# A change to a kernel

A Trainium2 kernel in raw Bass. Each change is traced through the code before it is run; then its result is given, and at the end why.

## The inputs

From the reference program:

~~~python
D_MODEL = 1024
BATCH = 1
SEQ = 512
DEPTH = 2
HEAD_DIM = 64
ROPE_THETA = 10000.0
Q_BLOCK = 128
A_HEADS = 8
A_KV_HEADS = 2
A_WINDOW = 128
B_HEADS = 4
IDX_HEADS = 4
IDX_DIM = 64
IDX_TOPK_MAX = 256
IDX_W_SCALE = (IDX_HEADS * IDX_DIM) ** -0.5
C_HEADS = 4
C_NOPE = 64
C_ROPE = 32
C_V = 64
C_Q_RANK = 256
C_KV_RANK = 128
A_Q = A_HEADS * HEAD_DIM
A_KV = A_KV_HEADS * HEAD_DIM
B_Q = B_HEADS * HEAD_DIM
B_KV = HEAD_DIM
IDX_Q = IDX_HEADS * IDX_DIM
IN_SPLITS = (A_Q, A_KV, A_KV, B_Q, B_KV, B_KV, IDX_Q, IDX_DIM, IDX_HEADS, C_Q_RANK, C_KV_RANK, C_ROPE)
IN_COLS = A_Q + 2 * A_KV + B_Q + 2 * B_KV + IDX_Q + IDX_DIM + IDX_HEADS + C_Q_RANK + C_KV_RANK + C_ROPE
MIX_WIDTH = A_HEADS * HEAD_DIM + B_HEADS * HEAD_DIM + C_HEADS * C_V
N_EXPERTS = 16
N_GROUPS = 4
EXPERTS_PER_GROUP = N_EXPERTS // N_GROUPS
TOP_K = 2
D_EXPERT = 256
DEEPNORM_ALPHA = (2 * DEPTH) ** 0.25
DEEPNORM_BETA = (8 * DEPTH) ** -0.25
LN_EPS = 1e-5
RMS_EPS = 1e-6
N_A_LAYERS = DEPTH // 2
def setup_inputs(seed=0):
    out = dict(first_inputs(seed))
    for name, value in second_inputs(seed + 1).items():
        if name != "x":
            out[name + "_2"] = value
    return out
def setup_inputs(seed=0):
    import zlib
    import numpy as np
    out = dict(_drawn_inputs(seed))
    spreads = {}
    factors = {'attn_sinks': 6.903, 'c_q_norm_g': 8.0, 'c_kv_norm_g': 8.0}
    for name, (base, spread) in spreads.items():
        noise = np.random.default_rng([zlib.crc32(name.encode()), seed]).standard_normal(out[name].shape)
        drawn = base * np.exp(spread * noise) if base else spread * noise
        out[name] = __import__('jax').numpy.asarray(drawn.astype(out[name].dtype))
    for name, factor in factors.items():
        out[name] = (out[name] * factor).astype(out[name].dtype)
    return out
~~~

## The kernel

This version passes the check below. Parts that the changes do not touch are left out, as marked.

~~~python
from contextlib import ExitStack
import numpy as np
import concourse.bass as bass
from concourse import mybir
F32, F32R, I32 = mybir.dt.float32, mybir.dt.float32r, mybir.dt.int32
ALU = mybir.AluOpType
ACT = mybir.ActivationFunctionType
AX = mybir.AxisListType
P, T, D, L = 128, 512, 1024, 2
KD = D // P
NT = T // P
HD = 64
# ... lines 13 to 15 left out
E, TOKG = 16, 4
# ... lines 17 to 41 left out
def build_program(nc, a, out):
    keys_dram = [nc.dram_tensor(f"keys_scratch_{n}", (P, KD * T), F32R, kind="Internal").ap() for n in ("hi", "lo")]
    with ExitStack() as ctx:
        cursor = [(nc.sbuf_base + 63) // 64 * 64]
        def sb(name, shape, dt=F32):
            size = int(np.prod(shape[1:])) * 4
            t = nc.alloc_sbuf_tensor_at(name, shape, dt, offset=cursor[0])
            cursor[0] += (size + 31) // 32 * 32
            assert cursor[0] <= nc.sbuf_usable_end, name
            return t
# ... lines 52 to 57 left out
        xs_hi = sb("xs_hi", [P, KD, T], F32R)
        at_xs_lo = cursor[0]
        xs_lo = sb("xs_lo", [P, KD, T], F32R)
# ... lines 61 to 69 left out
        rstd = sb("rstd", [P, T])
# ... lines 71 to 78 left out
        col = sb("attn_cols", [P, 4, 8])
        region0 = cursor[0]
        tabs, tabc = sb("rope_tab", [P, 2, T]), sb("rope_tab_c", [P, T])
# ... lines 82 to 88 stand in the diff
        region1 = cursor[0]
        heads = sb("heads", [P, N_ROPE, T])
        cfeat = sb("c_feat", [P, 3, T])
# ... lines 92 to 119 left out
        rt, pairs = sb("router_work", [P, 8, 64]), sb("router_pairs", [P, 2, 256])
# ... lines 121 to 157 left out
        gt2 = over(at_sums, "gates_by_slot", [E, SLOTS])
        gates_t = over(at_rstd, "logits", [E, T])
# ... lines 160 to 178 left out
        g_hi, g_lo = (over(at_rot, f"gates_{n}", [P, NT * E], F32R, at) for n, at in (("hi", 2048), ("lo", 2304)))
# ... lines 180 to 182 left out
        FOUR_LO = [w2_lo[:, 0, :], w2_lo[:, 1, :], w_lo[:, 0, 0:W_FULL], w_lo[:, 1, 0:W_FULL]]
        FOUR_BANKS = (0, 1, 5, 6, 7, 4)
        AHEAD = [[F_SIZE[FIRST[q][0]] for q in range(4)], [W_FULL] * 4]
# ... lines 186 to 191 stand in the diff
        w_landed = [sem(f"w_landed{s}") for s in range(RING)]
        w_hi_done = sem("w_hi_done")
        w_split = sem("w_split")
        acc_full = sem("acc_full")
        acc_free = [sem(f"acc_free{b}") for b in range(RING)]
        consts_made = sem("consts_made")
# ... lines 198 to 204 stand in the diff
        act_copied, heads_ready, qc_ready = sem("act_copied"), sem("heads_ready"), sem("qc_ready")
        kr_ready, kr_copied = sem("kr_ready"), sem("kr_copied")
        c_tile, c_hi_done, c_ready = sem("c_tile"), sem("c_hi_done"), sem("c_ready")
# ... lines 208 to 210 left out
        s_full, masked, p_exp, p_norm = sem("s_full"), sem("masked"), sem("p_exp"), sem("p_norm")
        pt_full, pt_copied = sem("pt_full"), sem("pt_copied")
# ... lines 213 to 220 stand in the diff
        group_ready, rank_full, sel_ready = sem("group_ready"), sem("rank_full"), sem("sel_ready")
        xt_full, xt_hi_done, xt_split = sem("x_rows_full"), sem("x_rows_hi_done"), sem("x_rows_split")
        xg_full, xg_by_act, xg_by_dve = sem("x_slots_full"), sem("x_slots_by_act"), sem("x_slots_by_dve")
        g_hi_done, g_split = sem("gates_hi_done"), sem("gates_split")
# ... lines 225 to 291 left out
        def norm_tile(m):
            return (tmp, rot)[m // 2 % 2][:, m % 2, :]
# ... lines 294 to 307 left out
        def hold(eng, sem_, value):
            eng.wait_ge(sem_, value)
            eng.sem_inc(waited, 1)
        block = ctx.enter_context(nc.Block())
        @block.sync
        def _(sp):
# ... lines 314 to 316 left out
            for s in range(2):
                half = slice(s * KD // 2, (s + 1) * KD // 2)
                sp.dma_start(x[:, half, :].rearrange("p k t -> p (k t)"),
                             a["xT"][:, half.start * T:half.stop * T]).then_inc(x_landed[s], 16)
                load(0, s, W_FULL, a["w_in"][4 + FIRST[s][1]])
            for dst, src in ((flat(tabs), a["tab"]), *((t[32 * q:32 * q + 32, :], a["tabc"][r:r + 32, :]) for t, r in ((tabc, 0), (sinc, 32)) for q in range(4)),
                             (mask_a[:, :], a["mask_a"]), (mask_c[:, :], a["mask_c"]), (tri[:, :], a["tri"]),
                             (ident[:, :], a["ident"]), (wr[:, :], a["w_router"]),
# ... lines 325 to 430 left out
        def _(pool):
# ... lines 432 to 436 left out
            def add_up(n0, values=None):
# ... lines 438 to 443 left out
                if values is not None:
                    nc.gpsimd.tensor_tensor(sum1[:, :], sum1[:, :], values[:, KD - 2, :], ALU.add).then_inc(sum_done, 1)
            for l in range(L):
# ... lines 447 to 472 left out
                for st in range(STEPS):
                    pool.wait_ge(dn_hi, 2 * (l * STEPS + st) + 2)
                    nc.gpsimd.tensor_tensor(m_lo[5][:, :], dn_stage[1][:, :], m_hi[5][:, :].bitcast(F32), ALU.subtract).then_inc(dn_lo_pool, 1)
# ... lines 476 to 499 left out
        def _(pe):
            def three(o, lh, ll, rh, rl_, start, stop):
                pe.matmul(o, lh, rh, start=start, stop=False)
                pe.matmul(o, lh, rl_, start=False, stop=False)
                return pe.matmul(o, ll, rh, start=False, stop=stop)
# ... lines 505 to 507 left out
            def first_tile(fill, outs):
                pe.wait_ge(xs_hi_done, 8 * fill + 1)
# ... lines 510 to 512 left out
                pe.wait_ge(xs_ready, 8 * fill + 1)
                for o, hi, _ in outs:
                    pe.matmul(o, hi, xs_lo[:, 0, :], start=False, stop=False)
            def first_pair(jp, ap, fill, banks, meanwhile=None):
                for s in range(2):
                    begin(jp, s, ap, s)
                for k in range(KD):
# ... lines 520 to 524 left out
                    pe.wait_ge(xs_ready, 8 * fill + k + 1)
# ... lines 526 to 530 left out
            def first_four(jp, ap, fill, M3=P, meanwhile=None):
# ... lines 532 to 534 left out
                for k in range(KD):
# ... lines 536 to 541 left out
                    pe.wait_ge(xs_ready, 8 * fill + k + 1)
# ... lines 543 to 548 left out
            def job(jp, s, ap, b, hi, lo, K=KD, M=P, waits=None, before=None, order=None, bank=None):
# ... lines 550 to 571 left out
            def layer_sums(n, n0):
# ... lines 573 to 576 left out
                if n % 2 == 0:
                    pe.wait_ge(sum_done, n + 1)
# ... lines 579 to 585 left out
                if n % 2:
                    pe.wait_ge(sum_done, n + 1)
# ... lines 588 to 590 left out
            def spread_mean(n, b):
                pe.wait_ge(mean_ready, n + 1)
# ... lines 593 to 595 left out
                last.then_inc(mean_out, 1)
# ... lines 597 to 619 left out
            def centred(m, b):
                pe.matmul(ps[:, b, :], ident[:, :], x[:, m, :], start=True, stop=False)
                for q in range(NT):
                    last = pe.matmul(ps[:, b, q * P:q * P + P], small[:, 8 + q:9 + q].to_broadcast([P, P]), ident[:, :],
                                     start=False, stop=q == NT - 1)
                last.then_inc(mean_out, 1)
# ... lines 626 to 721 left out
            def moe(l, c):
# ... lines 723 to 736 left out
                last.then_inc(xt_full, 1)
                for k in range(KD):
# ... lines 739 to 744 left out
                    for i, t in [(i, t) for t in range(NT) for i in range(4)] if k == 0 else [(i, t) for i in range(4) for t in range(NT)]:
                        if k == 0 and i == 0:
                            pe.wait_ge(sel_ready, l * NT + t + 1)
                        s0, n, half = parts_x[i]
# ... lines 749 to 752 left out
                pe.wait_ge(g_split, l + 1)
# ... lines 754 to 782 left out
                def down(st):
# ... lines 784 to 787 left out
                    for i in range(2):
                        pe.wait_ge((dn_lo, dn_lo_pool)[i], st0 + st + 1)
                        for f in range(2):
                            at = slice(f * P, f * P + P)
                            last = three(ps[:, 4 + 2 * (tile % 2) + i, :], ht_hi[:, st % 2, at], ht_lo[:, st % 2, at],
# ... lines 793 to 807 left out
                def back(m, tiles):
                    for i in tiles:
                        if i == NTILES - 1:
                            pe.wait_ge(ys_split, (l + 1) * NTILES)
                        for half in (xg_hi, xg_lo):
                            last = pe.matmul(ps[:, m % 2, :], half[:, i, m * P:m * P + P], selt[:, i, :],
                                             start=i == 0 and half is xg_hi, stop=i == NTILES - 1 and half is xg_lo)
# ... lines 815 to 829 left out
            for l in range(L):
# ... lines 831 to 843 left out
                if l == 0:
                    for s in range(2):
                        job(j, s, c, s, xs_hi, xs_lo, waits=(xs_ready, 0))
                else:
                    first_four(j, c, 2 * l, M3=68)
                for i in range(2 if l == 0 else 4, 17):
                    late = {2: 2, 3: 2}.get(i // 2, 0) if l > 0 else 0
                    job(j + i // 2, i % 2, c + i // 2 - late, i % 2, xs_hi, xs_lo, M={"kr": 64, "vb": 68}.get(FIRST[i][0], P),
# ... lines 852 to 867 left out
                for i in range(4):
                    for k in range(2):
# ... lines 870 to 872 left out
                        last = three(ps[:, UP_BANKS[i], :], w_hi[:, 1, m:m + P], w_lo[:, 1, m:m + P],
# ... lines 874 to 876 left out
                for i in range(2):
# ... lines 878 to 880 left out
                    three(ps[:, UP_BANKS[4 + i], :], w_hi[:, 1, m:m + P], w_lo[:, 1, m:m + P],
                          cs_hi[:, 2, :], cs_lo[:, 2, :], True, True).then_inc(acc_full, 1)
                for i in range(2):
# ... lines 884 to 887 left out
                    for t in (2 * i, 2 * i + 1):
                        last = three(ps[:, UP_BANKS[6 + i], 256 * (t % 2):256 * (t % 2) + 256],
# ... lines 890 to 903 left out
                with_stats(l * 16, lambda m: job(j + 9 + m // 2, m % 2, c + 12 + (m + 1) // 2, 1 - m % 2, xs_hi, xs_lo,
# ... lines 905 to 907 left out
                spread_mean(2 * l, CENTRE)
                centred(0, 4)
# ... lines 910 to 942 stand in the diff
                spread(3 * l + 2, [RB])
                keep_clock(3)
            def first_jobs(name, j, c, hi=xs_hi, lo=xs_lo):
                if name in PAIRED:
                    first_pair(j, c, FILL[name], PAIRED[name], lambda: norm_sums(SQ[name]))
                    spread(NORM[name], [RB])
                    for s in range(2):
                        job(j + 1, s, c, s, hi, lo)
# ... lines 951 to 953 left out
                for s in range(2):
                    job(j + 2, s, c, s, hi, lo, bank=FOUR_BANKS[4 + s])
                for s in range(2):
                    job(j + 3, s, c + 1, s, hi, lo)
            def dense(name):
                j, c, n = JS[name], AS[name], int(name[3])
                first_jobs(name, j, c)
                for g in range(2):
                    with pe.Fori(4 - 4 * g, GK) as i:
                        for s in range(2):
                            job(j + 15 * g + i, s, c + 15 * g + i, s, xs_hi, xs_lo)
                    h_tiles = (h_ready, n * 22 + g * GK)
# ... lines 966 to 977 left out
            def pooling():
                j, c = JS["pool"], AS["pool"]
                first_jobs("pool", j, c)
                with pe.Fori(2, 4) as i:
                    for s in range(2):
                        job(j + i, s, c + i, s, xs_hi, xs_lo)
# ... lines 984 to 987 left out
                with_stats(SQ["pool_out"], lambda m: job(j + 8 + m // 2, m % 2, c + 8 + m // 2, m % 2, xs_hi, xs_lo,
                                                         waits=(xs_ready, FILL["pool_out"] * 8) if m == 0 else None))
# ... lines 990 to 993 left out
            def dilated():
                j, c = JS["dilated"], AS["dilated"]
                def two_pairs(p2):
                    n_rope, n_unit, n_v = L * N_ROPE + p2 * 12, L * UNITS + p2 * 16, p2 * 6
                    for e in range(2):
# ... lines 999 to 1001 left out
                        for i in range(6):
                            hi, lo = (xs_hi, xs_lo) if i < 3 else (ks_hi, ks_lo)
# ... lines 1004 to 1009 left out
                            elif p2 + e > 0 or i > 1:
                                job(jp + i // 2, i % 2, cp + i // 2 - late, i % 2, hi, lo)
# ... lines 1012 to 1039 left out
        def _(act):
            copy = lambda o, i: nc.scalar.activation(o, i, ACT.Copy)
            def split(jp, s, n, free_at=None):
# ... lines 1043 to 1045 left out
                copy(w_hi[:, s, 0:n], stage[:, s, 0:n]).then_inc(w_hi_done, 1)
            def split_first(jp, q, n=W_FULL, free_at=None):
# ... lines 1048 to 1050 left out
                copy(FOUR_HI[q][:, 0:n], stage[:, q % 2, 0:n]).then_inc(w_hi_done, 1)
# ... lines 1052 to 1054 left out
            def take_x(name):
                for m in range(KD):
                    act.wait_ge(x_new, X_NEW[name] + m + 1)
                    t, hi = x[:, m, :], xs_hi[:, m, :]
                    if name == "dilated":
                        t, hi = by_class(t), by_class(hi, True)
                    nc.scalar.activation(hi, t, ACT.Identity, scale=ngain[:, GAIN[name], m:m + 1]).then_inc(xs_hi_done, 1)
                    if name == "ffn3" and m == 0:
                        split_first(JS[name], 3, W_FULL, 2 * AS[name])
                    square(SQ[name] + m, m % 2, x[:, m:m + 1, :])
# ... lines 1065 to 1071 stand in the diff
            def last_layer_norm():
                f = 2 * L
                for m in range(KD):
                    act.wait_ge(tile_ready, 8 * f + m + 1)
                    nc.scalar.activation(x[:, m, :], norm_tile(m), ACT.Identity, bias=lng[:, 3, m:m + 1], scale=lng[:, 2, m:m + 1])
                    nc.scalar.activation(xs_hi[:, m, :], norm_tile(m), ACT.Identity, bias=lng_f[:, 1, m:m + 1],
                                         scale=lng_f[:, 0, m:m + 1]).then_inc(xs_hi_done, 1)
                    act.drain()
                    square(SQ["ffn0"] + m, m % 2, x[:, m:m + 1, :])
            def rotate(c2, b, bank):
                act.wait_ge(acc_full, c2 + 1)
                for h in range(4):
                    last = copy(rot[32 * h:32 * h + 32, b, :], ps[32 * (h ^ 1):32 * (h ^ 1) + 32, bank, :])
                last.then_inc(rot_ready, 1)
            def attend(l):
# ... lines 1087 to 1101 left out
                for n in range(N + 6):
                    if n + 2 < N:
                        exps(n + 2)
                    if n < N:
# ... lines 1106 to 1109 left out
                        copy(probt[:, n % 2, 0:W], ps[:, 4 + n % 2, 0:W]).then_inc(pt_copied, 1)
                    if n - 4 in LAST:
                        B = LAST.index(n - 4)
# ... lines 1113 to 1115 left out
                        copy(xs_hi[:, ba["tiles"], ba["at"]:ba["at"] + P],
                             ps[:, 6 + B % 2, 0:nt * P].rearrange("p (a n) -> p a n", n=P)).then_inc(ot_hi_done, 1)
            def attend_wide(U, c0, hi_of):
# ... lines 1119 to 1125 left out
                def turned(n):
# ... lines 1127 to 1129 left out
                    copy(dprobt[n % 4], turned_bank[:, 0:768]).then_inc(pt_copied, 1)
                exps(0)
                exps(1)
                for p in range(N + 1):
# ... lines 1134 to 1137 left out
                    if p >= 1:
                        act.wait_ge(o_full, o0 + p)
                        copy(hi_of(U[2 * p - 2]), wide_out(p - 1)).then_inc(o_hi_done, 1)
# ... lines 1141 to 1152 left out
            def down_squares(n0, j1, c1, n_w, after, Y=y):
# ... lines 1154 to 1165 left out
                elif after in PAIRED:
# ... lines 1167 to 1170 left out
                elif after == "ffn3":
# ... lines 1172 to 1180 left out
                    split_first(j1 + 3, 2, W_FULL, m6)
                    last_square(1)
                    split_first(j1 + 3, 3, W_FULL, m7)
# ... lines 1184 to 1191 stand in the diff
                def hi(st, u):
                    if u < 4:
                        q = 2 * st + u // 2
                        b = GU_BUFFER[q]
                        act.wait_ge(gu_landed[b], 16 * (l * GU_USES[b] + GU_TURN[q] + 1))
                    else:
                        act.wait_ge(dn_landed[u - 4], 16 * (st0 + st + 1))
                    if st > 0 and u < 4:
                        act.wait_ge(gu_used, gu0 + 4 * (st - 1) + u + 1)
                    if st > 0 and u >= 4:
                        act.wait_ge(dn_used, 2 * (st0 + st - 1) + u - 3)
                    copy(parts(m_hi[u]), staged(st, u)).then_inc(gu_hi if u < 4 else dn_hi, 1)
                def silu(st):
                    act.wait_ge(gu_used, gu0 + 4 * st + 4)
# ... lines 1206 to 1215 stand in the diff
                    act.wait_ge(xg_full, 4 * (l * KD + k) + 1)
# ... lines 1217 to 1222 stand in the diff
                copy(gt2[:, T:SLOTS], ps[0:E, 1, 0:SLOTS - T]).then_inc(gt_copied, 1)
                act.wait_ge(row_full, l + 1)
# ... lines 1225 to 1233 stand in the diff
                    if st + 2 < STEPS:
                        hi(st + 2, 0)
                        hi(st + 2, 1)
                    if st + 2 < STEPS:
                        hi(st + 2, 2)
                    if st + 1 < STEPS:
                        silu(st + 1)
                    if st + 2 < STEPS:
                        hi(st + 2, 3)
                    if st + 1 < STEPS:
                        hi(st + 1, 4)
                        hi(st + 1, 5)
                    if st % 4 == 3:
# ... lines 1247 to 1249 left out
                        copy(xg_hi[:, tile, :], ps[:, b:b + 2, :].rearrange("p b t -> p (b t)")).then_inc(ys_hi_done, 1)
            for m in range(KD):
                if m % 4 == 0:
                    act.wait_ge(x_landed[m // 4], 16)
                copy(xs_hi[:, m, :], x[:, m, :]).then_inc(xs_hi_done, 1)
# ... lines 1255 to 1261 stand in the diff
                def index_relu(n):
                    qt, h = IX[n]
# ... lines 1264 to 1268 left out
                for i in range(17):
# ... lines 1270 to 1276 left out
                    elif i == 15:
                        act.wait_ge(w_landed[1], 16 * (j + 8) + 16)
                        act.wait_ge(acc_full, 2 * c + 16)
                        for to, of in zip(up_pieces(w_hi, True), up_pieces(stage, False)):
                            last = copy(to, of)
                        last.then_inc(w_hi_done, 1)
                    elif i < 15:
# ... lines 1284 to 1288 left out
                    elif kind == "c":
                        act.wait_ge(acc_full, 2 * c + i + 1)
                        copy(cfeat[:, n, :], ps[:, bank, :]).then_inc(c_copied, 1)
                        act.drain().then_inc(acc_free[i % 2], 1)
                    elif kind in ("va", "vb"):
                        N = P if kind == "va" else 68
                        act.wait_ge(acc_full, 2 * c + i + 1)
                        copy(rot[0:N, i % 2, :], ps[0:N, bank, :]).then_inc(v_evacuated, 1)
                        act.drain().then_inc(acc_free[i % 2], 1)
                    for at, m, N, o, turned in ((4, 0, 68, vb, 6), (9, 1, P, va, 5)):
                        if i == at:
                            act.wait_ge(v_turned, 2 * l + m + 1)
                            copy(flat(o), ps[:, turned, 0:NT * N]).then_inc(act_copied, 1)
# ... lines 1302 to 1304 left out
                    if i == 14:
                        for n in range(3):
                            act.wait_ge(c_tile, 3 * l + n + 1)
                            copy(cs_hi[:, n, :], cfeat[:, n, :]).then_inc(c_hi_done, 1)
                for i in range(4):
# ... lines 1310 to 1313 left out
                    copy(to[0:64, h, :], ps[0:64, bank, :]).then_inc(act_copied, 1)
                    copy(to[0:64, h + 1, :], ps[64:128, bank, :]).then_inc(act_copied, 1)
                    act.drain().then_inc(acc_free[(i + 1) % 2], 1)
                for i in range(2):
                    act.wait_ge(acc_full, 2 * c + 24 + i)
                    copy(vc[:, 2 * i:2 * i + 2, :].rearrange("p a b -> p (a b)"), ps[:, UP_BANKS[6 + i], :]).then_inc(act_copied, 1)
# ... lines 1320 to 1329 left out
                copy(gates_t[:, :], ps[0:E, 1, :]).then_inc(logits_copied, 1)
                act.drain().then_inc(acc_free[1], 1)
                act.wait_ge(logits_full, l + 1)
                nc.scalar.activation(rt[:, 1, :], ps[:, STAT, 0:NT * E], ACT.Tanh, scale=0.5).then_inc(r_tanh, 1)
# ... lines 1334 to 1344 left out
            def dense(name, after):
# ... lines 1346 to 1353 left out
                for g in range(2):
                    jg, c_g, n_g = j + 15 * g, c + 15 * g, 22 * n + GK * g
                    i0 = 2 - 2 * g
                    if name == "ffn2" and g == 0:
                        for ms in KEY_TILES:
                            silu_pair(jg + i0, c_g + i0, n_g + i0, W_FULL, W_FULL)
                            for m in ms:
                                act.wait_ge(hk_ready, m + 1)
                                copy(by_class(key_place(m)[0], True), by_class(y[:, m, :])).then_inc(hk_hi_done, 1)
# ... lines 1363 to 1383 left out
            for m in range(8):
# ... lines 1385 to 1388 left out
                copy(po_hi[:, m, :], tmp[:, m % 2, :]).then_inc(k_hi_done, 1)
            for m in range(8):
# ... lines 1391 to 1393 left out
                nc.scalar.activation(xs_hi[:, m, :], ps[:, m % 2, :], ACT.Identity, scale=pgain[:, m:m + 1]).then_inc(xs_hi_done, 1)
# ... lines 1395 to 1402 left out
            for p2 in range(2):
                for e in range(2):
# ... lines 1405 to 1412 left out
                    for i in range(7 if e == 0 else 0):
                        if i < 6:
                            act.wait_ge(acc_full, 2 * cp + 7 + i)
                            copy(rot[:, i % 2, :], ps[:, i % 2, :]).then_inc(v_evacuated, 1)
                            act.drain().then_inc(acc_free[i % 2], 1)
                            split(jp + 4 + i // 2, i % 2, W_FULL, 2 * cp + 7 + i)
                        if i >= 1:
                            act.wait_ge(v_turned, 2 * L + p2 * 6 + i)
                            copy(dv[:, :, P * (i - 1):P * i],
# ... lines 1422 to 1427 left out
        def _(v):
            V = nc.vector
            tt, ts, stt = V.tensor_tensor, V.tensor_scalar, V.scalar_tensor_tensor
            def split(jp, s, n):
                v.wait_ge(w_hi_done, 2 * jp + s + 1)
                tt(w_lo[:, s, 0:n], stage[:, s, 0:n], w_hi[:, s, 0:n].bitcast(F32), ALU.subtract).then_inc(w_split, 1)
            def split_first(jp, q, n=W_FULL):
                v.wait_ge(w_hi_done, 2 * jp + q + 1)
                tt(FOUR_LO[q][:, 0:n], stage[:, q % 2, 0:n], FOUR_HI[q][:, 0:n].bitcast(F32), ALU.subtract).then_inc(w_split, 1)
            def norm_columns(n, kind, n0):
# ... lines 1438 to 1443 left out
                if kind == "ln":
                    ts(mean, ps[:, STAT, 4:8], -1.0 / D, None, ALU.mult)
                    v.drain().then_inc(mean_ready, 1)
                    tt(t[:, 0:4], mean, mean, ALU.mult)
                    v.drain()
                    stt(var[:, 0:4], ps[:, STAT, 0:4], 1.0 / D, t[:, 0:4], ALU.mult, ALU.subtract)
                    v.drain()
                    ts(var[:, 0:4], var[:, 0:4], LN_EPS, None, ALU.add)
                elif kind == "rms":
# ... lines 1453 to 1479 left out
            def low_part(name, m):
                v.wait_ge(xs_hi_done, 8 * FILL[name] + m + 1)
                t, hi, lo = x[:, m, :], xs_hi[:, m, :].bitcast(F32), xs_lo[:, m, :]
                if name == "dilated":
# ... lines 1484 to 1510 stand in the diff
                norm(n, "ln", n0, meanwhile=centre)
                lag = 2
                for i in range(KD + lag):
                    if i < KD:
                        tt(norm_tile(i), src[:, i, :], ps[:, RB, :], ALU.mult).then_inc(tile_ready, 1)
                    if 1 <= i < KD - 1:
                        tt(src[:, i + 1, :], src[:, i + 1, :], ps[:, MB, :], ALU.add)
                    if i >= lag:
# ... lines 1519 to 1521 left out
                        else:
                            v.wait_ge(xs_hi_done, 8 * f + m + 1)
                            tt(xs_lo[:, m, :], x[:, m, :], xs_hi[:, m, :].bitcast(F32), ALU.subtract).then_inc(xs_ready, 1)
# ... lines 1525 to 1538 left out
            def attend(l, rounds):
# ... lines 1540 to 1545 left out
                def mask_scores(n):
# ... lines 1547 to 1554 left out
                    if un["last"] and BA[un["B"]]["sinks"]:
                        s_ = un["B"] % 2
                        v.drain()
                        tt(sink_e[:, s_, :], nmax[:, s_, :], nsink[:, :], ALU.subtract).then_inc(sink_in, 1)
# ... lines 1559 to 1580 left out
                def low(B):
# ... lines 1582 to 1585 left out
                    tt(xs_lo[:, at[0], at[1]], ps[:, 6 + B % 2, 0:nt * P].rearrange("p (a n) -> p a n", n=P),
                       xs_hi[:, at[0], at[1]].bitcast(F32), ALU.subtract).then_inc(ot_split, 1)
                for n in range(2):
                    mask_scores(n)
                for n in range(N + 8):
                    if n + 2 < N:
                        mask_scores(n + 2)
                    if n - 3 in LAST:
                        normalise(LAST.index(n - 3))
                    if n in ROUND_UNITS:
                        top_round(rounds[ROUND_UNITS.index(n)])
                    elif n == 47:
# ... lines 1598 to 1601 left out
                    elif n == 57:
# ... lines 1603 to 1605 left out
                    if n - 6 in LAST:
                        low(LAST.index(n - 6))
            def attend_wide(U, c0, hi_of, lo_of):
# ... lines 1609 to 1625 left out
                for p in range(N + 1):
# ... lines 1627 to 1633 left out
                    if p >= 1:
                        un = U[2 * (p - 1)]
                        v.wait_ge(o_hi_done, d0 // 2 + p)
                        tt(lo_of(un), wide_out(p - 1), hi_of(un).bitcast(F32), ALU.subtract).then_inc(o_split, 1)
# ... lines 1638 to 1644 left out
            def out_tiles(j1, c1, n_w, after, Y, add, tile=None):
# ... lines 1646 to 1658 left out
                elif after == "ffn3":
# ... lines 1660 to 1667 left out
            def router(l):
                v4 = lambda i: rt[:, i, :].rearrange("p (g e) -> p g e", e=TOKG)
                scores, biased, rank, chosen = rt[:, 2, :], rt[:, 3, :], rt[:, 4, :], rt[:, 5, :]
                gh = pairs[:, 0, 64:84]
                ts(scores, rt[:, 1, :], 0.5, 0.5, ALU.mult, ALU.add)
                v.drain()
                tt(biased.rearrange("p (t e) -> p t e", e=E), scores.rearrange("p (t e) -> p t e", e=E),
                   rbias[:, :].unsqueeze(1).to_broadcast([P, NT, E]), ALU.add)
# ... lines 1676 to 1692 left out
                tt(rt[:, 6, :], biased, chosen, ALU.mult)
                v.drain()
                gsum, grank = rt[:, 7, 0:16], rt[:, 7, 16:32]
# ... lines 1696 to 1708 left out
                tt(rt[:, 6, :], scores, chosen, ALU.mult)
                v.drain()
                total, inv = rt[:, 7, 32:36], rt[:, 7, 36:40]
                V.tensor_reduce(total, rt[:, 6, :].rearrange("p (t e) -> p t e", e=E), AX.X, ALU.add)
# ... lines 1713 to 1715 left out
                tt(rt[:, 0, :].rearrange("p (t e) -> p t e", e=E), rt[:, 6, :].rearrange("p (t e) -> p t e", e=E),
                   inv.unsqueeze(2).to_broadcast([P, NT, E]), ALU.mult).then_inc(gates_ready, 1)
            def row_low(l, half, t):
                at = slice(half * T, half * T + T)
                v.wait_ge(xt_hi_done, (2 * l + half) * NT + t + 1)
                tt(xt_lo[:, t, at], ps[:, 4 + t, :], xt_hi[:, t, at].bitcast(F32), ALU.subtract).then_inc(xt_split, 1)
            def slots_of(l, gh):
# ... lines 1723 to 1725 left out
                slot = rt[:, 7, 40:44]
# ... lines 1727 to 1760 left out
            def experts(l):
                gu0, st0 = l * 4 * STEPS, l * STEPS
                gate = rt[:, 4, 0:4 * NTILES]
                def lo(st, u):
                    if u < 4:
                        v.wait_ge(gu_hi, gu0 + 4 * st + u + 1)
                    else:
                        v.wait_ge(dn_hi, 2 * (st0 + st) + 1)
                    tt(parts(m_lo[u]), staged(st, u), parts(m_hi[u]).bitcast(F32), ALU.subtract)\
                        .then_inc(gu_lo if u < 4 else dn_lo, 1)
                def hidden_slot(st):
# ... lines 1772 to 1781 stand in the diff
                    v.wait_ge(xg_full, 4 * (l * KD + k) + 2)
# ... lines 1783 to 1797 stand in the diff
                        .then_inc(ht_split, 1)
                    if st + 2 < STEPS:
                        lo(st + 2, 0)
                        lo(st + 2, 1)
                    if st + 2 < STEPS:
                        lo(st + 2, 2)
                    if st + 1 < STEPS:
                        hidden_slot(st + 1)
                    if st + 2 < STEPS:
                        lo(st + 2, 3)
                    if st + 1 < STEPS:
                        lo(st + 1, 4)
# ... lines 1810 to 1813 left out
                    if st % 4 == 3:
# ... lines 1815 to 1817 left out
                        tt(xg_lo[:, tile, :], ps[:, b:b + 2, :].rearrange("p b t -> p (b t)"), xg_hi[:, tile, :].bitcast(F32),
                           ALU.subtract).then_inc(ys_split, 1)
            def scale_gate(ap, bank=0):
                v.wait_ge(acc_full, 2 * ap + 1)
                tt(tmp[:, 0, :], ps[:, bank, :], rstd[:, :], ALU.mult).then_inc(acc_free[0], 1)
                v.drain().then_inc(gate_scaled, 1)
            def hidden(ap, n, k, bank=1):
                v.drain()
                v.wait_ge(acc_full, 2 * ap + 2)
                tt(hh[:, :], ps[:, bank, :], rstd[:, :], ALU.mult).then_inc(acc_free[1], 1)
# ... lines 1828 to 1834 left out
                tt(hs_lo[:, bass.ds(k, 1), :], h3, hs_hi[:, bass.ds(k, 1), :].bitcast(F32), ALU.subtract).then_inc(h_ready, 1)
            v.sem_inc(w_split, RING)
            for b in range(RING):
                v.sem_inc(acc_free[b], 1)
            v.sem_inc(place_free, 1)
            v.sem_inc(sq_used, 2)
            v.sem_inc(tile_ready, KD)
            for m in range(KD):
                v.wait_ge(xs_hi_done, m + 1)
                tt(xs_lo[:, m, :], x[:, m, :], xs_hi[:, m, :].bitcast(F32), ALU.subtract).then_inc(xs_ready, 1)
# ... lines 1845 to 1852 stand in the diff
                j, c = l * JL, l * AL
                v.wait_ge(layer_landed, l * 48 + 48)
# ... lines 1855 to 1876 left out
                for i in range(17):
# ... lines 1878 to 1884 left out
                    elif kind == "c":
                        v.wait_ge(c_copied, 3 * l + n + 1)
# ... lines 1887 to 1892 left out
                    elif kind == "kr":
# ... lines 1894 to 1906 left out
                    if i == 14:
                        for n in range(3):
                            v.wait_ge(c_hi_done, 3 * l + n + 1)
                            tt(cs_lo[:, n, :], cfeat[:, n, :], cs_hi[:, n, :].bitcast(F32), ALU.subtract).then_inc(c_ready, 1)
# ... lines 1911 to 1937 left out
                v.wait_ge(r_tanh, l + 1)
# ... lines 1939 to 1947 left out
            def statistics(name):
# ... lines 1949 to 1952 left out
                V.tensor_copy(rstd[:, :], ps[:, RB, :])
# ... lines 1954 to 2059 left out
            def keys_input(ms):
                for m in ms:
                    stt(y[:, m, :], x[:, m, :], ngain[:, GAIN["keys"], m:m + 1], rstd[:, :], ALU.mult, ALU.mult).then_inc(hk_ready, 1)
                for m in ms:
                    v.wait_ge(hk_hi_done, m + 1)
                    hi, lo = key_place(m)
                    tt(by_class(lo, True), by_class(y[:, m, :]), by_class(hi, True).bitcast(F32), ALU.subtract).then_inc(hk_split, 1)
# ... lines 2067 to 2073 left out
            def pooled_low(m):
                v.wait_ge(k_hi_done, m + 1)
                tt(po_lo[:, m, :], tmp[:, m % 2, :], po_hi[:, m, :].bitcast(F32), ALU.subtract).then_inc(k_ready, 1)
            for m in range(KD):
# ... lines 2078 to 2082 left out
                tt(u0[:, 16:16 + T], ps[:, PAIRED["pool"][m] if m < 2 else m % 2, :], rstd[:, :], ALU.mult).then_inc(acc_free[m % 2], 1)
# ... lines 2084 to 2097 left out
                tt(t[:, 0:16], t[:, 0:16], u0[:, 16:32], ALU.subtract).then_inc(c_tile, 1)
            pooled_low(KD - 1)
            for m in range(KD):
                split(j + 5 + m // 2, m % 2, 2 * P if m < 6 else W_FULL)
                v.wait_ge(xs_hi_done, 8 * FILL["pool_out"] + m + 1)
                stt(xs_lo[:, m, :], ps[:, m % 2, :], pgain[:, m:m + 1], xs_hi[:, m, :].bitcast(F32), ALU.mult, ALU.subtract)\
                    .then_inc(xs_ready, 1)
# ... lines 2105 to 2177 left out
def lay_out(i):
# ... lines 2179 to 2182 left out
    for l in range(L):
# ... lines 2184 to 2196 left out
        rows = [wo[64 * h:64 * h + 64] for t in range(4) for h in (t, 4 + t)]
# ... lines 2198 to 2240 left out
~~~

## The check

Each version is built for the chip and then run in the instruction-level simulator with its race detector on. The run must end, and the outputs must be finite and agree with the reference within bounds. A version can fail by a data race, a semaphore race, a deadlock, NaN or inf, wrong values, a read of memory that it has not written, or a refusal by the build. The simulator fills memory that was never written with NaN and refuses most reads of bytes that still belong to an earlier tile.

## Change 1, to the kernel above

~~~diff
--- before.py
+++ after.py
@@ -82,7 +82,6 @@
         mask_a, mask_c = sb("mask_a", [P, 2 * P]), sb("mask_c", [P, T])
         tri = sb("ties", [P, 16])
         wr = sb("w_router", [P, KD * E])
-        wr_hi, wr_lo = sb("w_router_hi", [P, KD * E], F32R), sb("w_router_lo", [P, KD * E], F32R)
         rbias = sb("router_bias", [P, E])
         nsink, cg, lng = sb("neg_sinks", [P, 8]), sb("c_gain", [P, 3]), sb("ln_gain", [P, 4, KD])
         lng_f = sb("ln_gain_next", [P, 2, KD])
@@ -186,6 +185,7 @@
         ps = ctx.enter_context(nc.psum_tensor("ps", [P, 8, T], F32))
         STAT, RB, MB, CENTRE = 2, 3, 4, 0
         UP_BANKS = (5, 6, 7, 3, 4, 1, 0, 5)
+        MEANS = 5
         sem = lambda name: ctx.enter_context(nc.semaphore(name))
         const_landed, layer_landed, late_landed = sem("const_landed"), sem("layer_landed"), sem("late_landed")
         mask_landed = sem("mask_landed")
@@ -198,7 +198,7 @@
         tile_ready, xs_hi_done, xs_ready = sem("tile_ready"), sem("xs_hi_done"), sem("xs_ready")
         sq_ready, sq_used = sem("squares_ready"), sem("squares_used")
         mean_out = sem("mean_taken_out")
-        sum_done, mean_ready, routed = sem("sum_of_values_done"), sem("mean_ready"), sem("tile_routed")
+        sum_done, mean_ready = sem("sum_of_values_done"), sem("mean_ready")
         x_new, x_landed = sem("x_new"), [sem(f"x_landed{s}") for s in range(2)]
         stat_in, stat_full, rstd_ready, rb_full = sem("stat_in"), sem("stat_full"), sem("rstd_ready"), sem("rb_full")
         rot_ready = sem("rot_ready")
@@ -213,8 +213,8 @@
         o_full, o_hi_done, o_split = sem("o_full"), sem("o_hi_done"), sem("o_split")
         sink_in, sink_done, rows_ready = sem("sink_in"), sem("sink_done"), sem("rows_ready")
         ot_full, ot_hi_done, ot_split = sem("o_turned_full"), sem("o_turned_hi_done"), sem("o_turned_split")
-        h_ready, c_copied, wr_hi_done = sem("h_ready"), sem("c_copied"), sem("w_router_hi")
-        wr_ready, r_tanh, gates_ready = sem("w_router_ready"), sem("router_tanh"), sem("gates_ready")
+        h_ready, c_copied = sem("h_ready"), sem("c_copied")
+        r_tanh, gates_ready = sem("router_tanh"), sem("gates_ready")
         gu_landed = [sem(f"gate_up_landed{i}") for i in range(3)]
         dn_landed = [sem(f"down_landed{i}") for i in range(2)]
         dc_made, gid_ready = sem("dispatch_consts_made"), sem("group_of_tile_ready")
@@ -910,33 +910,23 @@
                 spread(3 * l + 1, [RB])
                 centred(2, 5)
                 centred(4, 6)
-                centred(5, 7)
                 def rows(k):
                     for t in range(NT):
                         last = pe.transpose(ps[:, 4 + t, (k % 4) * P:(k % 4) * P + P], x[:, k, t * P:t * P + P], ident[:, :])
                     return last
-                pe.wait_ge(wr_ready, 1)
                 pe.wait_ge(acc_free[1], c + 17)
                 for k in range(KD):
-                    if k < 2:
-                        pe.wait_ge(tile_ready, 8 * (2 * l + 1) + 2 * k + 1)
-                        centred(6 + k, 4 + k)
-                    pe.wait_ge(xs_ready, l * 16 + 8 + k + 1)
-                    last = three(ps[0:E, 1, :], wr_hi[:, k * E:k * E + E], wr_lo[:, k * E:k * E + E],
-                                 xs_hi[:, k, :], xs_lo[:, k, :], k == 0, k == KD - 1)
-                    if k < KD - 1:
-                        last.then_inc(routed, 1)
-                    if k == KD - 2:
-                        pe.wait_ge(tile_ready, 8 * (2 * l + 1) + KD)
-                        rows(0)
-                        rows(1)
+                    pe.wait_ge(xs_hi_done, l * 16 + 8 + k + 1)
+                    last = pe.matmul(ps[0:E, 1, :], wr[:, k * E:k * E + E], x[:, k, :], start=k == 0, stop=k == KD - 1)
                 last.then_inc(acc_full, 1)
-                rows(2)
-                rows(3).then_inc(xt_full, 1)
+                rows(0)
                 hold(pe, logits_copied, l + 1)
                 for t in range(NT):
                     last = pe.transpose(ps[:, STAT, t * E:t * E + E], gates_t[:, t * P:t * P + P], ident[0:E, 0:E])
                 last.then_inc(logits_full, 1)
+                for k in range(1, 4):
+                    last = rows(k)
+                last.then_inc(xt_full, 1)
                 moe(l, c)
                 spread_mean(2 * l + 1, MB)
                 keep_clock(1)
@@ -1065,7 +1055,7 @@
             def layer_norm(f, g):
                 for m in range(KD):
                     act.wait_ge(tile_ready, 8 * f + m + 1)
-                    for o in (x[:, m, :], xs_hi[:, m, :]):
+                    for o in (x[:, m, :], xs_hi[:, m, :]) if f % 2 == 0 else (x[:, m, :],):
                         last = nc.scalar.activation(o, norm_tile(m), ACT.Identity, bias=lng[:, g + 1, m:m + 1],
                                                     scale=lng[:, g, m:m + 1])
                     last.then_inc(xs_hi_done, 1)
@@ -1184,8 +1174,6 @@
             def rows_high(l, half):
                 act.wait_ge(xt_full, 2 * l + half + 1)
                 for t in range(NT):
-                    if half == 0 and t in (0, 3):
-                        act.wait_ge(routed, l * (KD - 1) + (1 if t == 0 else KD - 1))
                     copy(xt_hi[:, t, half * T:half * T + T], ps[:, 4 + t, :]).then_inc(xt_hi_done, 1)
             def moe(l):
                 gu0, st0 = l * 4 * STEPS, l * STEPS
@@ -1206,10 +1194,6 @@
                     nc.scalar.activation(sg_slot[:, st % 2, :].rearrange("p (f n) -> p f n", f=2), gate_or_up(st, 0), ACT.Silu).then_inc(silu_done, 1)
                 act.preload_act_table(ACT.Silu)
                 rows_high(l, 1)
-                for u in range(3):
-                    hi(0, u)
-                act.wait_ge(gates_ready, l + 1)
-                copy(g_hi[:, :], rt[:, 0, :]).then_inc(g_hi_done, 1)
                 by_tile = lambda ap: ap.rearrange("p (a n) -> p a n", n=P)
                 for k in range(KD):
                     b, at = 4 * (k % 2), slice(k * P, k * P + P)
@@ -1217,6 +1201,11 @@
                     copy(xg_hi[:, 0:NT, at], by_tile(ps[:, b, :])).then_inc(xg_by_act, 1)
                     act.wait_ge(xg_full, 4 * (l * KD + k) + 4)
                     copy(xg_lo[:, NT:NTILES, at], by_tile(ps[:, b + 3, 0:SLOTS - T])).then_inc(xg_by_act, 1)
+                    if k < 3:
+                        hi(0, k)
+                    if k == 3:
+                        act.wait_ge(gates_ready, l + 1)
+                        copy(g_hi[:, :], rt[:, 0, :]).then_inc(g_hi_done, 1)
                 hi(0, 3)
                 act.wait_ge(gt_full, l + 1)
                 copy(gt2[:, 0:T], ps[0:E, 0, :])
@@ -1225,9 +1214,10 @@
                 copy(slot_row[:, :], ps[:, 3, :]).then_inc(row_copied, 1)
                 hi(0, 4)
                 hi(0, 5)
-                for u in range(4):
+                for u in range(3):
                     hi(1, u)
                 silu(0)
+                hi(1, 3)
                 for st in range(STEPS):
                     act.wait_ge(ht_full, st0 + st + 1)
                     copy(ht_hi[:, st % 2, :], ps[:, 2 + st % 2, 0:256]).then_inc(ht_hi_done, 1)
@@ -1255,7 +1245,6 @@
                 if m % 4 == 3:
                     split(0, m // 4, W_FULL)
             act.wait_ge(const_landed, 256)
-            copy(wr_hi[:, :], wr[:, :]).then_inc(wr_hi_done, 1)
             for l in range(L):
                 j, c = l * JL, l * AL
                 act.preload_act_table(ACT.Exp)
@@ -1484,27 +1473,28 @@
                     t, hi, lo = by_class(t), by_class(hi, True), by_class(lo, True)
                 stt(lo, t, ngain[:, GAIN[name], m:m + 1], hi, ALU.mult, ALU.subtract).then_inc(xs_ready, 1)
             def attention_norm(n, f, n0):
-                by_tensor = (0, 2, 4, 5, 6, 7)
+                by_tensor = (0, 2, 4)
                 def centre():
-                    v.wait_ge(mean_out, n // 3 * KD + 1)
+                    v.wait_ge(mean_out, n // 3 * MEANS + 1)
                     for m in (1, 3):
                         tt(x[:, m, :], x[:, m, :], ps[:, CENTRE, :], ALU.add)
                     v.drain()
                 norm(n, "ln", n0, meanwhile=centre)
                 V.tensor_copy(rstd[:, :], ps[:, RB, :])
                 v.drain()
-                for i in range(KD + 3):
+                for i in range(KD):
                     if i in by_tensor:
-                        v.wait_ge(mean_out, n // 3 * KD + by_tensor.index(i) + 2)
-                        tt(norm_tile(i), ps[:, 4 + by_tensor.index(i) % 4, :], rstd[:, :], ALU.mult).then_inc(tile_ready, 1)
-                    elif i < KD:
+                        v.wait_ge(mean_out, n // 3 * MEANS + by_tensor.index(i) + 2)
+                        tt(norm_tile(i), ps[:, 4 + by_tensor.index(i), :], rstd[:, :], ALU.mult).then_inc(tile_ready, 1)
+                    else:
                         tt(norm_tile(i), x[:, i, :], rstd[:, :], ALU.mult).then_inc(tile_ready, 1)
-                    if i >= 3:
-                        v.wait_ge(xs_hi_done, 8 * f + i - 2)
-                        tt(xs_lo[:, i - 3, :], x[:, i - 3, :], xs_hi[:, i - 3, :].bitcast(F32), ALU.subtract).then_inc(xs_ready, 1)
+                    if i + 2 in (5, 6, 7):
+                        tt(x[:, i + 2, :], x[:, i + 2, :], ps[:, CENTRE, :], ALU.add)
+                        v.drain()
+                v.sem_inc(xs_ready, KD)
             def layer_norm(n, f, src, n0, last=False):
                 def centre():
-                    v.wait_ge(mean_out, n // 3 * KD + KD)
+                    v.wait_ge(mean_out, n // 3 * MEANS + MEANS)
                     for m in range(2):
                         tt(src[:, m, :], src[:, m, :], ps[:, MB, :], ALU.add)
                     v.drain()
@@ -1772,10 +1762,6 @@
                     v.wait_ge(silu_done, st0 + st + 1)
                     by_f = lambda t: t[:, st % 2, :].rearrange("p (f n) -> p f n", f=2)
                     stt(by_f(h_slot), by_f(sg_slot), gate[:, st:st + 1], gate_or_up(st, 1), ALU.mult, ALU.mult).then_inc(h_done, 1)
-                v.wait_ge(g_hi_done, l + 1)
-                tt(g_lo[:, :], rt[:, 0, :], g_hi[:, :].bitcast(F32), ALU.subtract).then_inc(g_split, 1)
-                for u in range(3):
-                    lo(0, u)
                 by_tile = lambda ap: ap.rearrange("p (a n) -> p a n", n=P)
                 for k in range(KD):
                     b, at = 4 * (k % 2), slice(k * P, k * P + P)
@@ -1783,15 +1769,21 @@
                     ts(xg_lo[:, 0:NT, at], by_tile(ps[:, b + 1, :]), 1.0, None, ALU.mult).then_inc(xg_by_dve, 1)
                     v.wait_ge(xg_full, 4 * (l * KD + k) + 3)
                     ts(xg_hi[:, NT:NTILES, at], by_tile(ps[:, b + 2, 0:SLOTS - T]), 1.0, None, ALU.mult).then_inc(xg_by_dve, 1)
+                    if 1 <= k <= 3:
+                        lo(0, k - 1)
+                    if k == 4:
+                        v.wait_ge(g_hi_done, l + 1)
+                        tt(g_lo[:, :], rt[:, 0, :], g_hi[:, :].bitcast(F32), ALU.subtract).then_inc(g_split, 1)
                 lo(0, 3)
                 v.wait_ge(gs_full, l + 1)
                 V.tensor_reduce(gate.rearrange("p (a j) -> p a j", j=4),
                                 ps[:, 2, 0:NTILES * E].rearrange("p (a g j) -> p a j g", g=4, j=4), AX.X, ALU.add)
                 v.drain()
                 lo(0, 4)
-                for u in range(4):
+                for u in range(3):
                     lo(1, u)
                 hidden_slot(0)
+                lo(1, 3)
                 for st in range(STEPS):
                     v.wait_ge(ht_hi_done, st0 + st + 1)
                     tt(ht_lo[:, st % 2, :], ps[:, 2 + st % 2, 0:256], ht_hi[:, st % 2, :].bitcast(F32), ALU.subtract)\
@@ -1845,8 +1837,6 @@
                 if m % 4 == 3:
                     split(0, m // 4, W_FULL)
             v.wait_ge(const_landed, 256)
-            v.wait_ge(wr_hi_done, 1)
-            tt(wr_lo[:, :], wr[:, :], wr_hi[:, :].bitcast(F32), ALU.subtract).then_inc(wr_ready, 1)
             for name in ("ffn0_out", "ffn1_out", "ffn2_out", "ffn3_out"):
                 ts(ngain[:, GAIN[name], :], ngain[:, GAIN[name], :], 0.5, None, ALU.mult)
             for l in range(L):
~~~

### Trace

1. The hunks in order.
   - SBUF names `wr_hi` and `wr_lo` go.
   - `MEANS = 5` arrives.
   - Semaphores `routed`, `wr_hi_done` and `wr_ready` go.
   - PE: `centred` drops to tiles 0, 2, 4 (banks 4, 5, 6). The router becomes one fp32 matmul per k from `wr` and `x`, gated by `xs_hi_done`. `rows(1..3)` move behind the logits transposes.
   - ACT `layer_norm`: for odd `f` only `x` is written.
   - ACT `rows_high`: the `routed` waits go.
   - ACT and DVE `moe`/`experts`: weight splits (`hi`, `lo`) and gate splits move into the `k` loop, and unit 3 of step 1 moves behind `silu(0)`/`hidden_slot(0)`.
   - Setup: the `wr` splits go.
   - DVE `attention_norm`: tiles 5, 6, 7 are centred in the loop, the `xs_hi_done` waits and `xs_lo` subtractions go, and `v.sem_inc(xs_ready, KD)` comes at the end. `layer_norm` waits with `MEANS`.

2. Removed names. The printed uses of `wr_hi`, `wr_lo`, `wr_ready`, `wr_hi_done` and `routed` are all in removed lines. `wr` is loaded by the sync queue, and ACT and DVE still execute `wait_ge(const_landed, 256)` before layer 0. PE reaches `wr` only after `xs_hi_done` 9, which ACT raises well after that wait, so the load is ordered before the read. SBUF use shrinks.

3. Count of `mean_out`. Per layer PE raises it for `spread_mean(2l, CENTRE)`, three `centred` calls and `spread_mean(2l+1, MB)`: 1 + 3 + 1 = 5. For n = 1, `n // 3` is 0: `centre` waits for 1, and tiles 0, 2, 4 wait for 2, 3, 4. Layer 0's later norm waits for 5. For n = 4 the waits are 6, then 7, 8, 9, and n = 5 waits for 10. Each matches its increment.

4. Centring of tiles 5 to 7. At i = 3 the loop adds bank 0 to tile 5, at i = 4 to tile 6, at i = 5 to tile 7. Tile 5 is read at i = 5. A `v.drain()` follows each addition. Tiles 1 and 3 are centred in `centre`, and 0, 2, 4 by PE. All eight are covered once. Bank 0 holds the mean until i = 5. PE's next printed writes go to bank 1 and, after `xs_hi_done` reaches the last tile, to 4 to 7, and those follow DVE's last `tile_ready`.

5. Router order on PE. For l = 0, k = 0 it waits for 9, k = 3 for 12, k = 7 for 16. For l = 1 the values are 25, 28, 32. ACT's `last.then_inc(xs_hi_done, 1)` now sits on the activation that writes `x[:, m, :]`, so each `x` tile is complete before the matmul. Operands are both fp32 in SBUF, with 16 output partitions and 512 fp32 columns, one bank. The Trainium skill's PSUM page gives exactly 512 fp32 to a bank, and `start=k == 0` opens the group. The operands are legal.

6. Does `rows(0)` collide with `centred` readers in banks 4, 5, 6? DVE reads those at i = 0, 2, 4 and increments `tile_ready`. ACT consumes it before `xs_hi_done`, and PE has waited for all eight. Those reads are ordered before the writes.

7. Slots of `norm_tile`. The function returns `(tmp, rot)[m // 2 % 2][:, m % 2, :]`.
   - m = 0: `tmp[:, 0]`; m = 1: `tmp[:, 1]`; m = 2: `rot[:, 0]`; m = 3: `rot[:, 1]`.
   - m = 4 to 7: the same four again.

   What holds DVE's write of tile 4 until ACT has read tile 0? In the earlier loop, i = 3 executed `v.wait_ge(xs_hi_done, 8 * f + 1)`, so tile 0's read was complete before i = 4 wrote its slot. Likewise i = 4 waited for tile 1 before i = 5, and i = 6 waited for tile 3 before i = 7.

8. The new loop for f = 1. Entry i = 0 waits for `mean_out` 2 and writes `tmp[:, 0]`, giving `tile_ready` its 9th count. ACT waits for that and reads `tmp[:, 0]` into `x[:, 0]`. Entry i = 1 has no wait. Entry i = 2 waits for `mean_out` 3. Entry i = 3 has no foreign wait and only its own addition and drain. Entry i = 4 waits for `mean_out` 4 and writes `tmp[:, 0]` again.

   Could `mean_out` 4 carry ACT's progress? It is raised by PE's `centred(4, 6)`, which stands before PE's first wait on `xs_hi_done`. No printed wait between `spread(3l+1)` and `centred(4, 6)` depends on ACT's tile 0. `v.drain()` concerns DVE alone. `tile_ready` runs from DVE to ACT, not back. No path leads from ACT's read of tile 0 to DVE's write of tile 4.

9. The same gap exists for tiles 1/5 (`tmp[:, 1]`), 2/6 (`rot[:, 0]`) and 3/7 (`rot[:, 1]`). Entries 5, 6 and 7 have no wait at all. ACT may well keep pace in time, because it now runs one activation per tile, but that is timing, and the architecture page of the Trainium skill says the engines run in parallel and synchronise only through semaphores. The two accesses are unordered in both layers. `layer_norm` keeps its lag of 2 with the `xs_hi_done` wait, so it is not affected.

10. `xs_ready`. The end of the loop adds 8, so later fills still count 8 per fill. `xs_hi` and `xs_lo` for fill 2l+1 are no longer written, and no printed PE line reads them for that fill. Removing `routed` from `rows_high` fits, as the router no longer reads them.

11. Expert interleaving. ACT does `hi(0, 0..2)` after k = 0, 1, 2. DVE does `lo(0, 0..2)` at k = 1, 2, 3, each behind `gu_hi`. ACT's gate copy at k = 3 waits for `gates_ready`, raised in DVE's router earlier. DVE at k = 4 waits for `g_hi_done`. Each producer stands earlier than its consumer, with no cycle. `hi(1, 3)` after `silu(0)` and `lo(1, 3)` after `hidden_slot(0)` repeat the arrangement of the steady loop. PE's step bodies are partly left out, and nothing printed makes them wait in a circle.

12. Weighing. Counts, operands and the router's inputs hold. The slot reuse in step 8 has lost its only back-pressure, and it is unordered on every schedule, first at layer 0, tile 4. A happens-before detector should report DVE's write of `tmp[:, 0, :]` against ACT's read. Wrong values would need ACT to fall four tiles behind, which is less likely. The forecast is a data race.

Verdict before the run: it fails with a data race (chance of passing: 8 in 100).

### Result

The version failed with a data race.

~~~text
RaceCondition: Single-core race (core 0)
WRITE(tmp_59) without proper synchronization with prior op READ(tmp_59) which is Activation instruction #267, but this WRITE is only synchronized with Activation instructions through #266.
Prior Instruction I-14991 : ACT Activation wait:S[tile_ready]>=9 out=[dt.float32@x_49_set:[[4096, 128], [1, 512]]] in=[dt.float32@tmp_59_set:[[1024, 128], [1, 512]], dt.float32@ln_gain_76_set+8:[[32, 128], [1, 1]], dt.float32@ln_gain_76_set:[[32, 128], [1, 1]], 0] func=ActivationFunctionType.Identity  update:S[xs_hi_done]++1
Current Instruction I-19596 : DVE TensorTensor wait:S[mean_taken_out]>=4 out=[dt.float32@tmp_59_set:[[1024, 128], [1, 512]]] in=[dt.float32@ps_set+3072:[[4096, 128], [1, 512]], dt.float32@rstd_58_set:[[512, 128], [1, 512]]] op=AluOpType.mult  update:S[tile_ready]++1
~~~

## Trying a fix

Steps 7 to 9 found it: I-14991, behind `tile_ready` 9, reads tile 0 from `tmp`; I-19596, behind `mean_taken_out` 4, writes tile 4 there from bank 6 (offset 3072). Entries 4 to 7 need `xs_hi_done` to reach `8 * f + i - 3` first.

~~~diff
--- before.py
+++ after.py
@@ -1484,4 +1484,6 @@
                 v.drain()
                 for i in range(KD):
+                    if i >= 4:
+                        v.wait_ge(xs_hi_done, 8 * f + i - 3)
                     if i in by_tensor:
                         v.wait_ge(mean_out, n // 3 * MEANS + by_tensor.index(i) + 2)
~~~

Entry 4 now waits for 9 in layer 0 and 25 in layer 1, the counts that ACT raises after reading tile 0; entries 5 to 7 follow in step. ACT needs only `tile_ready` increments of earlier entries, so no circle arises. No slot or count changes. The remaining risk is an ordering that the removed waits for tiles 4 to 7 gave to left-out lines, though `r_tanh` later orders DVE behind ACT. Chance of passing: 85 in 100.

The patched version passed the check.

The run confirms the four waits: each reused slot now waits for ACT's read, and the counts, router and expert reordering passed with them; the patched version was not run on a chip. The patch cures the fault. It gives up only DVE's freedom to run four tiles ahead of ACT and keeps the whole change. `layer_norm` keeps its own `xs_hi_done` wait, so the printed lines show no other place to mend.

## Why change 1 failed

The deciding rule is in the Trainium skill's architecture page: engines are ordered only by semaphores, and unsynced access to the same memory is a real hazard. Before the change, the wait ahead of the `xs_lo` subtraction, `v.wait_ge(xs_hi_done, 8 * f + i - 2)`, was also the back-pressure on the reused slots. Change 1 removed it and put no other wait in its place, so a chip could overwrite an unread tile if ACT lagged by four tiles; that was not run.

The trace in hindsight. Steps 7 and 8 decided it, and both hold: the slot map, the lost wait, and the finding that `mean_out` 4 carries nothing from ACT's read of tile 0.

Step 9's further pairs, 1/5, 2/6 and 3/7, follow from the same code, but the message does not name them; the patched version guards them too, and no run tested their waits alone. Its pass, with the router, centring, `mean_out` counts and expert reordering of steps 3 to 6, 10 and 11 unchanged, settles those doubts for the simulator. Step 11's absence of a circle on PE rested partly on left-out lines.

To carry over. When a change removes a consumer-side computation together with its `wait_ge`, check which reused slots that wait also protected: map each tile to its slot and find, for every later write to a slot, a wait that carries, directly or through other engines, the other engine's read of the tile before it.
